# A change to a kernel

A Trainium2 kernel in Tile. Each change is traced through the code before it is run; then its result is given, and at the end why.

## The inputs

From the reference program:

~~~python
D_MODEL = 1024
BATCH = 1
SEQ = 4096
DEPTH = 1
DEC_BATCH = 8
DEC_SEQ = 8
PAST_LEN = 4096
PAGE_SIZE = 128
HEAD_DIM = 64
ATTN_HEADS = D_MODEL // 128
KV_HEADS = max(1, ATTN_HEADS // 4)
Q_PER_KV = ATTN_HEADS // KV_HEADS
ATTN_DIM = ATTN_HEADS * HEAD_DIM
KV_DIM = KV_HEADS * HEAD_DIM
WINDOW = 128
ATTN_BLOCK = WINDOW
MEM_HEADS = 4
MEM_DIM = MEM_HEADS * HEAD_DIM
N_MEM = 256
CONV_DIM = D_MODEL - ATTN_DIM - MEM_DIM
CONV_W = 3
CONV_BUF = CONV_W - 1
MIX_DIM = CONV_DIM + ATTN_DIM + MEM_DIM
IN_DIM = 4 * CONV_DIM + 2 * ATTN_DIM + 2 * KV_DIM + 2 * MEM_DIM
RMS_EPS = 1e-6
kernel_name = "hymba_conv_swa_sink_memxattn_step"
_drawn_inputs = setup_inputs
def setup_inputs(seed: int = 0) -> dict:
    key = jax.random.key(seed)
    ks = jax.random.split(key, 20)
    f32 = jnp.float32
    nrm = lambda k, shp, sc: jax.random.normal(k, shp, f32) * sc
    return {
        "x_prompt": nrm(ks[0], (BATCH, SEQ, D_MODEL), 1.0),
        "x_sample": nrm(ks[1], (DEC_BATCH, DEC_SEQ, D_MODEL), 1.0),
        "mem_prompt": nrm(ks[2], (BATCH, N_MEM, D_MODEL), 1.0),
        "cache_win_k": nrm(ks[3], (DEPTH, DEC_BATCH, WINDOW, KV_HEADS, HEAD_DIM), 1.0),
        "cache_win_v": nrm(ks[4], (DEPTH, DEC_BATCH, WINDOW, KV_HEADS, HEAD_DIM), 1.0),
        "state_conv": nrm(ks[5], (DEPTH, DEC_BATCH, CONV_BUF, CONV_DIM), 1.0),
        "cache_mem_k": nrm(ks[6], (DEPTH, DEC_BATCH, N_MEM, MEM_HEADS, HEAD_DIM), 1.0),
        "cache_mem_v": nrm(ks[7], (DEPTH, DEC_BATCH, N_MEM, MEM_HEADS, HEAD_DIM), 1.0),
        "norm_pre": 1.0 + nrm(ks[8], (DEPTH, D_MODEL), 0.05),
        "norm_post": 1.0 + nrm(ks[9], (DEPTH, D_MODEL), 0.05),
        "norm_mem": 1.0 + nrm(ks[10], (DEPTH, D_MODEL), 0.05),
        "w_in": nrm(ks[11], (DEPTH, D_MODEL, IN_DIM), D_MODEL ** -0.5),
        "conv_w": nrm(ks[12], (DEPTH, CONV_W, CONV_DIM), CONV_W ** -0.5),
        "attn_sinks": nrm(ks[13], (DEPTH, ATTN_HEADS), 0.5),
        "w_mem_kv": nrm(ks[14], (DEPTH, D_MODEL, 2 * MEM_DIM), D_MODEL ** -0.5),
        "w_out": nrm(ks[15], (DEPTH, MIX_DIM, D_MODEL), MIX_DIM ** -0.5),
    }
def setup_inputs(seed=0):
    import zlib
    import numpy as np
    out = dict(_drawn_inputs(seed))
    spreads = {}
    factors = {'attn_sinks': 8.0}
    for name, (base, spread) in spreads.items():
        noise = np.random.default_rng([zlib.crc32(name.encode()), seed]).standard_normal(out[name].shape)
        drawn = base * np.exp(spread * noise) if base else spread * noise
        out[name] = jnp.asarray(drawn.astype(out[name].dtype))
    for name, factor in factors.items():
        out[name] = (out[name] * factor).astype(out[name].dtype)
    return out
~~~

## The kernel

This version passes the check below. Parts that the changes do not touch are left out, as marked.

~~~python
from contextlib import ExitStack
import concourse.bass as bass
import concourse.tile as tile
from concourse import mybir
from concourse.masks import make_identity
from concourse._compat import with_exitstack
F32 = mybir.dt.float32
F32R = mybir.dt.float32r
U8 = mybir.dt.uint8
AF = mybir.ActivationFunctionType
ALU = mybir.AluOpType
AX = mybir.AxisListType
P = 128
D = 1024
KT = D // P
KH = KT // 2
HD = 64
NS = 64
NB = 8
NT = 4096 + NS
HW = 416
BW = 2 * HW
NBLK = NT // BW
RG = 104
RJ = BW // RG
CT = 256
# ... lines 27 to 29 left out
NEG = -3.0e38
PRODUCTS = (("A11", "B11"), ("S2", "T2"), ("A12", "B21"), ("S3", "T3"), ("S1", "T1"), ("A22", "T4"), ("S4", "B22"))
NP_ = len(PRODUCTS)
# ... lines 33 to 39 stand in the diff
def hybrid_layer(ctx: ExitStack, tc: tile.TileContext, a: dict):
    nc = tc.nc
    TE, V, S, G, DMA = nc.tensor, nc.vector, nc.scalar, nc.gpsimd, nc.sync
    const = ctx.enter_context(tc.tile_pool(name="const", bufs=1))
# ... lines 44 to 67 stand in the diff
    tp = [pool(own, f"t{n}") for n in range(3)]
    rp = [pool(own, f"r{n}") for n in range(4)]
    early = ExitStack()
    wp.append(pool(early, "w5"))
# ... lines 72 to 74 left out
    def ring(pools):
        order = list(pools)
        def next_():
            order.append(order.pop(0))
            return order[-1]
        next_.order = order
# ... lines 81 to 95 stand in the diff
        return x_of().tile([P, KH, HW], F32, tag="x", name=name)
    def store(dst, src):
        G.dma_start(dst, src)
# ... lines 99 to 109 left out
    def load_raw(key, o, queue=DMA):
        b, g, q, _ = key
# ... lines 112 to 117 left out
    def fill(key):
        split_w(key, raws.pop(key))
    def fill_sum(key):
        b, g, q, o = key
        w = split_w(key, raws[key] if o == "S2" else raws.pop(key))
        t = wd[GROUPS[g][q], o] = tc.dram_tile([P, 2, 512], F32, name=f"wd{g}_{q}{o}")
        store(t, f(w))
    def sums(b, g, q):
        r = {o: raws.pop((b, g, q, o)) for o in ("A11", "A21", "A22")}
        G.tensor_tensor(r["A22"], r["A21"], r["A22"], op=ALU.add)
        G.tensor_tensor(r["A21"], r["A11"], r["A21"], op=ALU.subtract)
        V.tensor_tensor(r["A11"], r["A22"], r["A11"], op=ALU.subtract)
        raws[b, g, q, "S1"], raws[b, g, q, "S3"], raws[b, g, q, "S2"] = r["A22"], r["A21"], r["A11"]
    def last_sum(b, g, q):
        t = raws.pop((b, g, q, "A12"))
        V.tensor_tensor(t, t, raws.pop((b, g, q, "S2")), op=ALU.subtract)
# ... lines 134 to 148 stand in the diff
        return gpre[:, kk : kk + 1]
    def x_scale(b, o):
        x, half = xs[b, o], int(o[2]) - 1
        for k in range(KH):
            V.scalar_tensor_tensor(x[:, k], x[:, k], gain_of(o, k), rows[b][:, half * HW : (half + 1) * HW], op0=ALU.mult, op1=ALU.mult)
    def x_gain(b, o):
# ... lines 155 to 157 left out
    def x_sum(b, o):
        x, y, to = {"T1": ("B12", "B11", None), "T3": ("B22", "B12", "B12"), "T2": ("B22", "T1", "B11"), "T4": ("B21", "T2", "B21")}[o]
        t = raw_x(f"x{b}{o}") if to is None else xs[b, to]
        V.tensor_tensor(t, xs[b, x], xs[b, y], op=ALU.subtract)
        xs[b, o] = t
    SLOT = {h: i for i, (_, h) in enumerate(PRODUCTS)}
    operand = {}
# ... lines 165 to 172 stand in the diff
        for k in range(KH):
# ... lines 174 to 181 stand in the diff
        if g < 0:
            queue.dma_start(t[:NS], a["x_s"])
            queue.dma_start(t[NS:RG], a["x_p"][: RG - NS, :])
# ... lines 185 to 192 left out
    def row_factors(b):
        r = factors.pop(b)
        G.tensor_scalar(r[:RG, 0:RJ], r[:RG, 0:RJ], 1.0 / D, EPS, op0=ALU.mult, op1=ALU.add)
        G.tensor_tensor(r[:RG, 0:RJ], r[:RG, 0:RJ], mhalf[:RG, 0:RJ], op=ALU.pow)
        G.dma_start(rowd[b].rearrange("(i p) -> p i", p=RG), r[:RG, 0:RJ])
    def row_spread(b, queue=DMA):
        rows[b] = rbp.tile([P, BW], F32, tag="rb", name=f"rb{b}")
        queue.dma_start(rows[b], rowd[b].partition_broadcast(P))
    def z_rows(b, z):
        z = z.rearrange("p a b n -> p a (b n)")
        w = z.shape[1]
        V.tensor_tensor(z, z, rows[b].unsqueeze(1).to_broadcast([P, w, BW]), op=ALU.mult)
    def flat(z):
# ... lines 206 to 241 stand in the diff
            us_of.append(tiny.tile([P, NB, 10], F32, tag="us", name=f"us{ct}", bufs=2))
            DMA.dma_start(us_of[ct][:, :, 0:2], a["convst"][ct])
    def finish_conv(b, ct, z1, z2):
        zc, zg, zh, zb = flat(z1[:, 0]), flat(z1[:, 1]), flat(z2[:, 0]), flat(z2[:, 1])
# ... lines 246 to 259 stand in the diff
                V.tensor_copy(ub[:, 0:2], ub_prev[ct])
            V.tensor_tensor(ub[:, 2:], zc[:, ns:], zh[:, ns:], op=ALU.mult)
            ub_prev[ct] = tiny.tile([P, 2], F32, tag=f"tail{ct}", name=f"tail{b}_{ct}", bufs=2)
# ... lines 263 to 310 stand in the diff
                if (b, g) == (0, 0):
                    continue
                s0 = at[b, g, 0]
                qs = range(len(GROUPS[g]))
                if b == 0 or (b, g) == (1, 0):
# ... lines 316 to 330 stand in the diff
                        keys = [(b, g, q, o) for q in qs]
                        if o[0] == "S":
# ... lines 333 to 354 stand in the diff
            for t, o in ((s(5, 2), "B11"), (s(5, 4), "T2"), (s(5, 4), "B21"), (s(5, 6), "T3"),
                         (at[b, 0, 0], "T1"), (at[b, 0, 1], "T4"), (at[b, 0, 2], "B22")):
                job_at(t, lambda b=b, o=o: x_split(b, o))
# ... lines 358 to 370 stand in the diff
        sink, nsink = (keep.tile([P, 8], F32, name=n) for n in ("sink", "nsink"))
        third["sink"], third["nsink"] = sink, nsink
        wmask = third["wmask"] = keep.tile([P, 2, P], U8, name="wmask")
# ... lines 374 to 377 left out
        third["pre"] = right.enter_context(tc.tile_pool(name="pre", bufs=1, side="right"))
        third["parts"] = third["pre"].tile([P, 12, CT], F32, tag="q", name="mparts").rearrange("p (a b) n -> p a b n", a=6)
        third["parts"] = third["parts"].rearrange("p a b n -> p a (b n)")
        third["mrows"] = third["pre"].tile([P, 4, P + CT], F32, tag="k", name="mrows").rearrange("p a n -> p (a n)")
        third["mem"] = mem_stack.enter_context(tc.tile_pool(name="mem", bufs=3, side="right"))
# ... lines 383 to 391 left out
        third[k] = xm, wm
# ... lines 393 to 398 left out
        S.activation(t, t, AF.Square, accum_out=mss[:, i : i + 1])
# ... lines 400 to 405 left out
            third["acc"] = [third["ps"].tile([P, 512], F32, tag="m", name=f"mem_acc{m}") for m in range(2)]
        xm, wm = third.pop(k)
        xs, wl = (third["parts"][:, 2 * (k % 3) + i].bitcast(F32R) for i in range(2))
        xs = xs.rearrange("p (a n) -> p a n", a=2)
# ... lines 410 to 414 left out
        V.tensor_tensor(wl, wm, f(wh), op=ALU.subtract)
# ... lines 416 to 419 left out
        k, xs, wh, wl = third.pop("sum")
# ... lines 421 to 427 left out
            V.tensor_scalar(o, third["acc"][m], mss[:, 2 * m : 2 * m + 1], None, op0=ALU.mult)
# ... lines 429 to 432 left out
        t = third["ps"].tile([P, 512], F32, tag="m", name="mkt").rearrange("p (j m k) -> p j m k", j=2, m=2)
# ... lines 434 to 443 left out
    def first_chunk():
        mem_stack.close()
        third["place"] = pool(right, "place", side="right").tile([P, KT, CT], F32, name="mix0")
        third["work"] = mem_stack.enter_context(tc.tile_pool(name="work", bufs=4, side="right"))
        chunk_load(0)
        chunk = chunks[0]
# ... lines 450 to 453 left out
    def plan_third():
        n0 = at[NBLK - 1, 0, 3]
        third_at = lambda n, fn: pieces_at.setdefault(n0 + n, []).append(fn)
# ... lines 457 to 464 left out
        for i in range(4):
            load_at(n0 + 2 * i, lambda i=i: mem_rows(i))
            job_at(n0 + 2 * i + 2, lambda i=i: mem_row_sums(i))
# ... lines 468 to 481 stand in the diff
    def x1_slot(s):
# ... lines 483 to 489 stand in the diff
        w, raw = x1_slot(j), wo_raw.pop(j)
        wo[k][h] = w
        S.copy(w[:, 0], raw)
        V.tensor_tensor(w[:, 1], raw, f(w[:, 0]), op=ALU.subtract)
    def product(w, h, bank, first, last, more):
# ... lines 495 to 501 stand in the diff
    def evict(p, acc, z1, z2):
        c = acc[:, : z2.shape[1], :HW]
        h = lambda z, half: z[:, :, half]
        add = lambda dst, other: V.tensor_tensor(dst, c, other, op=ALU.add)
# ... lines 506 to 546 left out
    def spare(*names):
        for n in names:
            if n[0] == "z":
                yield zp[int(n[1])].tile([P, 2, 2, HW], F32, tag="z", name="nat").rearrange("p a b n -> p (a b n)")
            else:
                yield xp[int(n[1])].tile([P, KH, HW], F32, tag="x", name="nat").rearrange("p k n -> p (k n)")
    pieces_at, ends_at, zs_of = {}, {}, {}
    chunks = {}
# ... lines 555 to 579 stand in the diff
    def step(i):
        b, g, p = steps[i]
        plain = (b, g) == (0, 0)
# ... lines 583 to 589 stand in the diff
        else:
            (wo_, xo), c, begin, end = PRODUCTS[p], "AYAYZYZ"[p], p in (0, 1, 4), True
        if begin:
            zs_of.setdefault("acc", {})[c] = accumulator(f"c{b}_{g}_{p}")
        acc = zs_of["acc"][c]
# ... lines 595 to 601 left out
        for fn in jobs[half:]:
# ... lines 603 to 607 left out
        if plain and end:
            S.copy(zs_of[b, g][p % 2 == 0][:, :, (p - 4) // 2], acc[:, :, :HW])
        elif not plain:
            evict(p, acc, *zs_of[b, g])
# ... lines 612 to 618 stand in the diff
        for o in ("A11", "A22"):
            for q in range(2):
                load_raw((0, 0, q, o), o)
            if o == "A11":
                x_load(0, "B12")
        plan_ends()
        plan_start()
# ... lines 626 to 647 stand in the diff
        psa.close()
        ps = {tag: ctx.enter_context(tc.tile_pool(name=f"ps{tag}", bufs=1 if tag == "pv" else 2, space=bass.MemoryType.PSUM))
              for tag in ("s", "t", "z", "pv")}
        vp = ctx.enter_context(tc.tile_pool(name="vp", bufs=5, side="right"))
        yp = ctx.enter_context(tc.tile_pool(name="yp", bufs=2, side="right"))
        bq = att.enter_context(tc.tile_pool(name="bq", bufs=1))
        places = {tag: att.enter_context(tc.tile_pool(name=tag, bufs=1 if tag == "yn" else 2))
                  for tag in ("sm", "p", "yn", "pt", "pv")}
        keys = att.enter_context(tc.tile_pool(name="keys", bufs=1))
        places["xpt"] = att.enter_context(tc.tile_pool(name="xpt", bufs=2))
        bp = {"k": keys, "vT": att.enter_context(tc.tile_pool(name="vT", bufs=1)), "q": bq}
        mixp = att.enter_context(tc.tile_pool(name="mixp", bufs=1))
        late = att.enter_context(tc.tile_pool(name="late", bufs=1))
        third["gpost"] = late.tile([P, D], F32, name="gpost")
        third["spare"] = late.tile([P, 2, 512], F32R, name="parts")
# ... lines 663 to 671 stand in the diff
            return third["ps"].tile([P, 512], F32, tag="m", name=name)
        if tag == "pv":
            return ps[tag].tile([P, 2, 512], F32, tag=tag, name=name)[:, 0]
        return ps[tag].tile([P, 512], F32, tag=tag, name=name)
    def work(shape, tag, name):
        if ps is None:
            return third["work"].tile(shape, F32, tag="u", name=name)
        return places[tag].tile(shape, F32, tag=tag, name=name)
    class Pipe:
        def __init__(self):
            self.waiting, self.due, self.t = [], {}, 0
        def add(self, pair):
            left, right, both = pair
            self.waiting += [(left, None), (right, both)]
        def start(self):
            values, transposes, factors = self.due.pop(self.t, ([], [], []))
            at = lambda n: self.due.setdefault(self.t + n, ([], [], []))
            if self.waiting:
                unit, both = self.waiting.pop(0)
# ... lines 691 to 700 left out
        def drain(self):
            while self.waiting or self.due:
# ... lines 703 to 710 left out
    class Chunk:
# ... lines 712 to 715 left out
        def pool(self, tag):
            return third["pre"] if self.c == 0 or self.c % 2 else bp[tag]
# ... lines 718 to 762 left out
        def cross_pair(self, j, band_values):
            c, pts = self.c, [[], []]
            def both():
# ... lines 766 to 771 left out
                gate = self.mix[:, 2 + j, :]
                V.tensor_tensor(gate, gate, o, op=ALU.mult)
            return *(self.cross_unit(2 * j + hh, pts[hh]) for hh in range(2)), both
        def cross_unit(self, h, pts):
# ... lines 776 to 782 stand in the diff
                    TE.matmul(s[:, i, :], q[:, i * P : i * P + P], third["mk"][:, part, h, :], start=part == 0, stop=part == 1)
            V.tensor_reduce(mx[:, :nb], s, axis=AX.X, op=ALU.max)
            V.tensor_scalar(nm[:, :nb], mx[:, :nb], -SCALE, None, op0=ALU.mult)
# ... lines 786 to 825 left out
        def window_unit(self, i, kvh, steps):
# ... lines 827 to 829 left out
            for half in range(2):
                s = psum("s", f"ws{b}_{kvh}_{half}")
                s3 = s.rearrange("p (h k) -> p h k", h=2)
                for hh in range(2):
                    for part in range(2):
                        TE.matmul(s3[:, hh, :], self.q[:, 4 + 2 * (2 * half + hh) + kvh, i * P : i * P + P],
# ... lines 836 to 854 stand in the diff
            yield 1
            t = psum("t", f"wt{b}_{kvh}")
# ... lines 857 to 869 left out
    def chunk_load(c):
        if c < NCH:
            chunks[c] = Chunk(c)
            chunks[c].load_queries() if c == 2 else chunks[c].load_keys()
            chunks[c].load_keys() if c == 2 else chunks[c].load_queries()
    def transpose_to(dst, srcs, name):
        t = psum("t", name)
        off = 0
        for s_, r in srcs:
# ... lines 879 to 884 stand in the diff
        km, (p, on, pt) = big[:, 0:8].rearrange("p (a b) n -> p a b n", a=2), (big[:, i] for i in (8, 9, 10))
        qb = big[:, 11].rearrange("p (j b c) -> p j b c", j=2, b=nb)
        vm = (mixp, yp)[bh].tile([P, KT, CT], F32, tag="mix", name=f"svm{bh}", bufs=1).rearrange("p (a b) n -> p a b n", a=2)
# ... lines 888 to 898 left out
        s = psum("s", f"sms{bh}")[:, :256]
        for b in range(nb):
# ... lines 901 to 907 stand in the diff
        V.reciprocal(rd[:, 0:1], den[:, 0:1])
        V.tensor_scalar(p, p, rd[:, 0:1], None, op0=ALU.mult)
# ... lines 910 to 933 left out
    def sample_window():
        keys = bp["k"].tile([P, 4, P + CT], F32, tag="k", name="skc").rearrange("p a n -> p (a n)")
# ... lines 936 to 957 left out
        sm = [sms[i // 2][:, i % 2] for i in range(4)]
# ... lines 959 to 968 left out
        for half, s3 in enumerate(both):
            for i in range(2):
                pr = 2 * half + i
# ... lines 972 to 990 stand in the diff
        yield
        pt = work([P, 512], "pt", "swpt")
        transpose_to(pt, [(sm[i][:, 0:P], P) for i in range(4)], "swt0")
# ... lines 994 to 999 left out
        TE.matmul(o, vn, ptn, start=True, stop=False)
# ... lines 1001 to 1013 left out
    class Block:
# ... lines 1015 to 1020 left out
        def split(self):
# ... lines 1022 to 1032 left out
            V.tensor_tensor(lo, src, f(hi), op=ALU.subtract)
            self.hl = [hi, lo]
        def run(self, last, start, split, starts):
# ... lines 1036 to 1042 stand in the diff
                    split()
                acc = psum("z", f"y{b}_{p}")[:, : c1 - c0]
                j, passes = 0, 3 if m == P else 2
                for k in range(KT):
                    if k in starts:
                        start()
                    for l, r in ((0, 0), (1, 0), (0, 1)) if m == P else ((0, 0), (0, 1)):
                        TE.matmul(acc, self.hl[l][:, k], wo[k][c0 // 512][:, r, c0 % 512 : c0 % 512 + c1 - c0], start=j == 0, stop=j == passes * KT - 1)
                        j += 1
                if m < P:
                    S.copy(yn[:m, c0:c1], acc[m : 2 * m])
                    V.tensor_tensor(acc[:m], acc[:m], yn[:m, c0:c1], op=ALU.add)
                end = last and p == 2
                if not end:
                    V.tensor_tensor(yn[:m, c0:c1], acc[:m], gpost[:m, c0:c1], op=ALU.mult)
                S.activation((psum("t", "sq") if end else acc)[:m, : c1 - c0], acc[:m], AF.Square, scale=float(D) ** -0.5, accum_out=st[:m, p : p + 1])
                if last and p == 1:
                    V.tensor_tensor(st[:m, 0:1], st[:m, 0:1], st[:m, 1:2], op=ALU.add)
            p = len(parts) - 1
            V.tensor_scalar(st[:m, 3:4], st[:m, 0:1], st[:m, p : p + 1], EPS, op0=ALU.add, op1=ALU.add)
            G.tensor_tensor(st[:m, 3:4], st[:m, 3:4], mhalf[:m, 0:1], op=ALU.pow)
            if last:
                V.tensor_tensor(yn[:m, 768:D], acc[:m], gpost[:m, 768:D], op=ALU.mult)
            for cs in (slice(0, 512), slice(512, D)) if last else (slice(0, D),):
                V.scalar_tensor_tensor(self.xr[:m, cs], yn[:m, cs], st[:m, 3:4], self.xr[:m, cs], op0=ALU.mult, op1=ALU.add)
                DMA.dma_start(dst[:, cs], self.xr[:m, cs])
# ... lines 1069 to 1090 left out
    def run(i, start, starts=(2, 6)):
        def split():
            if i + 1 < len(blocks) and blocks[i + 1].b != 32:
                blocks[i + 1].split()
        if i != 1:
            split()
        if i + 2 < len(blocks):
            blocks[i + 2].load()
        if blocks[i].b == 32:
            blocks[i].split()
        blocks[i].run(i == len(blocks) - 1, start, split if i == 1 else lambda: None, starts)
    stages = [sample_mem(0), sample_mem(1), sample_window()]
    sample_at = {}
    for i, quarters in enumerate(((1, 3, 5, 7, 9), (8, 11, 13, 15, 16), (0, 8, 10, 12))):
        for n in quarters:
            sample_at.setdefault(n, []).append(stages[i])
# ... lines 1107 to 1112 stand in the diff
    for i in range(31):
        run(i, late_start if i >= 26 else start, (0, 2, 4, 6) if i < 2 else (2, 6))
    for stage in stages:
        for _ in stage:
# ... lines 1117 to 1135 left out
    cols = []
    cat = np.arange
    for ct in range(2):
# ... lines 1139 to 1212 left out
~~~

## The check

Each version is built for the chip and then run in the instruction-level simulator with its race detector on. The run must end, and the outputs must be finite and agree with the reference within bounds. A version can fail by a data race, a semaphore race, a deadlock, NaN or inf, wrong values, a read of memory that it has not written, or a refusal by the build. The simulator fills memory that was never written with NaN and refuses most reads of bytes that still belong to an earlier tile. Tile gives a tile its slot at its first write; tiles of one tag take their slots in the order in which the code first writes them, while other ready work may be reordered; a deadlock over slots is found when the kernel is built.

## Change 1, to the kernel above

~~~diff
--- before.py
+++ after.py
@@ -33,7 +33,9 @@
 PLAIN = (("A21", "B11"), ("A11", "B11"), ("A21", "B12"), ("A11", "B12"), ("A22", "B21"), ("A12", "B21"), ("A22", "B22"), ("A12", "B22"))
 GROUPS = (((14, 15), (16, 17)), ((0, 1), (2, 3)), ((4, 5), (6, 7)), ((18, 19), (20, 21)), ((12, 13),), ((8, 9), (10, 11)))
 NG = len(GROUPS)
-XS = 2 * KH * HW
+XR = 448
+XS = KH * XR
+UNSCALED = 2
 def f(ap):
     return ap.bitcast(F32)
 @with_exitstack
@@ -44,24 +46,20 @@
     tiny = ctx.enter_context(tc.tile_pool(name="tiny", bufs=3))
     gpre = const.tile([P, KT], F32, name="gpre")
     S.dma_start(gpre, a["gpre"])
-    ident = const.tile([P, P], F32, name="ident")
-    make_identity(nc, ident)
     mhalf = const.tile([P, 8], F32, name="mhalf")
     G.memset(mhalf, -0.5)
     gmem = const.tile([P, KT], F32, name="gmem")
     convw = const.tile([P, 2, 3], F32, name="convw")
     mss = const.tile([P, 4], F32, name="mss")
-    zs = const.tile([P, 14, NS], F32, name="zs")
-    mix_s = const.tile([P, 8, NS], F32, name="mix_s")
     rowd = [tc.dram_tile([BW], F32, name=f"rowd{b}") for b in range(NBLK)]
     qd = tc.dram_tile([2, 7, P, NT], F32R, name="qd")
     vd = tc.dram_tile([P, NT], F32, name="vd")
     md = tc.dram_tile([KT, P, NT], F32, name="md")
     gd = tc.dram_tile([D], F32, name="gd")
     pool = lambda where, name, bufs=1, **k: where.enter_context(tc.tile_pool(name=name, bufs=bufs, **k))
-    x1 = pool(ctx, "x1").tile([P, 6 * XS], F32R, name="x1")
+    x1 = pool(ctx, "x1").tile([P, 11 * XS], F32R, name="x1")
     x2 = ExitStack()
-    x6 = pool(x2, "x2").tile([P, XS], F32R, name="x2")
+    x6 = pool(x2, "x2").tile([P, 3 * XS], F32R, name="x2")
     own = ExitStack()
     zp = [pool(own, f"z{n}") for n in range(3)]
     wp = [pool(own, f"w{n}") for n in range(5)]
@@ -81,15 +79,24 @@
         return next_
     z_of, w_of, t_of, r_of, x_of = (ring(pools) for pools in (zp, wp, tp, rp, xp))
     def slot(i):
-        return (x6[:, :] if i == 6 else x1[:, i * XS : (i + 1) * XS]).rearrange("p (a k n) -> p a k n", a=2, k=KH)
+        places = [x1[:, n * XS : (n + 1) * XS] for n in range(11)] + [x6[:, n * XS : (n + 1) * XS] for n in range(3)]
+        return [t.rearrange("p (k n) -> p k n", k=KH)[:, :, :HW] for t in places[2 * i : 2 * i + 2]]
     psa = ExitStack()
     banks = {"c": pool(psa, "c", 4, space=bass.MemoryType.PSUM)}
     def accumulator(name):
         return banks["c"].tile([P, 2, 512], F32, tag="c", name=name)
     def z_tile(name):
         return z_of().tile([P, 2, 2, HW], F32, tag="z", name=name)
-    def temp(name):
-        return t_of().tile([P, 2 + BW], F32, tag="t", name=name)
+    def temp(name, conv=None):
+        if conv == 1:
+            t_of.order.remove(tp[2])
+            t_of.order.append(tp[2])
+            where = tp[2]
+        else:
+            where = t_of()
+            while conv == 0 and where is tp[2]:
+                where = t_of()
+        return where.tile([P, BW + (64 if where is tp[2] else 0)], F32, tag="t", name=name)
     def raw_w(name):
         return r_of().tile([P, 512], F32, tag="r", name=name)
     def raw_x(name):
@@ -134,15 +141,16 @@
         raws[b, g, q, "S4"] = t
     rows, nat, factors = {}, {}, {}
     xs = {}
-    def x_load(b, o, parts=KH):
+    def x_load(b, o, k0=0, k1=KH):
         kh, g0 = int(o[1]) - 1, (2 * b + int(o[2]) - 1) * HW
-        t = xs[b, o] = raw_x(f"x{b}{o}")
+        if k0 == 0:
+            xs[b, o] = raw_x(f"x{b}{o}")
+        t = xs[b, o]
         g = g0
         while g < g0 + HW:
             src, off, n = (a["xt0"], g, 320) if g < 320 else (a["xt"][(g - 320) // 384], (g - 320) % 384, 384)
             w = min(n - off, g0 + HW - g)
-            for k in range(0, KH, parts):
-                DMA.dma_start(t[:, k : k + parts, g - g0 : g - g0 + w], src[:, KH * kh + k : KH * kh + k + parts, off : off + w])
+            DMA.dma_start(t[:, k0:k1, g - g0 : g - g0 + w], src[:, KH * kh + k0 : KH * kh + k1, off : off + w])
             g += w
     def gain_of(o, k):
         kk = KH * (int(o[1]) - 1) + k
@@ -165,8 +173,8 @@
     def x_split(b, o, at=None):
         x, s = xs[b, o], slot(SLOT[o] if at is None else at)
         operand[o] = s
-        S.copy(s[:, 0], x)
-        V.tensor_tensor(s[:, 1], x, f(s[:, 0]), op=ALU.subtract)
+        S.copy(s[0], x)
+        V.tensor_tensor(s[1], x, f(s[0]), op=ALU.subtract)
     def x_split_gain(b, o, meanwhile):
         x, s = xs[b, o], slot(SLOT[o])
         operand[o] = s
@@ -174,8 +182,8 @@
             if k == 1:
                 meanwhile()
             g = gain_of(o, k)
-            S.mul(s[:, 0, k], x[:, k], g)
-            V.scalar_tensor_tensor(s[:, 1, k], x[:, k], g, f(s[:, 0, k]), op0=ALU.mult, op1=ALU.subtract)
+            S.mul(s[0][:, k], x[:, k], g)
+            V.scalar_tensor_tensor(s[1][:, k], x[:, k], g, f(s[0][:, k]), op0=ALU.mult, op1=ALU.subtract)
     def row_load(j, t=None, queue=DMA):
         t = nat[j] = (raw_x(f"nat{j}").rearrange("p k n -> p (k n)") if t is None else t)[:, :D]
         g = RG * j - NS
@@ -206,36 +214,43 @@
         return z.rearrange("p a n -> p (a n)")
     def tokens(b):
         return slice(BW * b, BW * (b + 1))
-    def finish_parts(b, z, idx, zsi):
+    def finish_parts(b, z, idx):
         z = flat(z)
-        if b == 0:
-            S.copy(zs[:, zsi, :], z[:, :NS])
-        if idx == 0 and b == NBLK - 1:
-            kl = temp("kl")
-            S.copy(kl[:, :P], z[:, BW - P :])
-            store(a["o_kp"], kl[:, :P])
-        hi = temp(f"zh{b}_{idx}")[:, :BW].bitcast(F32R)
-        S.copy(hi, z)
-        lo = z.bitcast(F32R)
-        V.tensor_tensor(lo, z, f(hi), op=ALU.subtract)
-        store(f(qd[0, idx, :, tokens(b)]), f(hi))
-        store(f(qd[1, idx, :, tokens(b)]), f(lo))
+        made = []
+        def round_():
+            if idx == 0 and b == NBLK - 1:
+                kl = temp("kl")
+                S.copy(kl[:, :P], z[:, BW - P :])
+                store(a["o_kp"], kl[:, :P])
+            hi = temp(f"zh{b}_{idx}")[:, :BW].bitcast(F32R)
+            made.append(hi)
+            S.copy(hi, z)
+            store(f(qd[0, idx, :, tokens(b)]), f(hi))
+        def rest():
+            lo = z.bitcast(F32R)
+            V.tensor_tensor(lo, z, f(made[0]), op=ALU.subtract)
+            store(f(qd[1, idx, :, tokens(b)]), f(lo))
+        return round_, rest
     def finish_v(b, z):
-        t = temp(f"v{b}")[:, :BW]
-        S.copy(t, flat(z))
-        if b == 0:
-            S.copy(zs[:, 5, :], t[:, :NS])
-        if b == NBLK - 1:
-            store(a["o_vp"], t[:, BW - P :])
-        store(vd[:, tokens(b)], t)
-    def finish_gate(b, z, idx, zsi):
+        def copy():
+            t = temp(f"v{b}")[:, :BW]
+            S.copy(t, flat(z))
+            if b == NBLK - 1:
+                store(a["o_vp"], t[:, BW - P :])
+            store(vd[:, tokens(b)], t)
+        return copy, lambda: None
+    def finish_gate(b, z, idx):
         z = flat(z)
-        th = temp(f"th{b}_{idx}")[:, :BW]
-        S.activation(th, z, AF.Tanh, scale=0.5)
-        V.scalar_tensor_tensor(th, th, 1.0, z, op0=ALU.add, op1=ALU.mult)
-        if b == 0:
-            V.tensor_copy(zs[:, zsi, :], th[:, :NS])
-        store(md[idx, :, tokens(b)], th)
+        made = []
+        def tanh():
+            th = temp(f"th{b}_{idx}")[:, :BW]
+            made.append(th)
+            S.activation(th, z, AF.Tanh, scale=0.5)
+        def gate():
+            th = made[0]
+            V.scalar_tensor_tensor(th, th, 1.0, z, op0=ALU.add, op1=ALU.mult)
+            store(md[idx, :, tokens(b)], th)
+        return tanh, gate
     ub_prev, us_of = [None, None], []
     def us_load():
         for ct in range(2):
@@ -246,14 +261,15 @@
         n, ns = BW, NS if b == 0 else 0
         m = n - ns
         own_ = {}
-        def gate():
-            th = temp(f"cth{b}_{ct}")[:, :BW]
+        def tanh():
+            th = own_["th"] = temp(f"cth{b}_{ct}", 0)[:, :BW]
             S.activation(th, zg, AF.Tanh, scale=0.5)
-            ub = own_["ub"] = temp(f"ub{b}_{ct}")[:, : 2 + m]
+        def product():
+            ub = own_["ub"] = temp(f"ub{b}_{ct}", 1)[:, : 2 + m]
             if ns:
                 us = us_of[ct]
                 V.memset(ub[:, 0:2], 0.0)
-                G.tensor_tensor(us[:, :, 2:10], zc[:, :ns].rearrange("p (b t) -> p b t", b=NB),
+                V.tensor_tensor(us[:, :, 2:10], zc[:, :ns].rearrange("p (b t) -> p b t", b=NB),
                                 zh[:, :ns].rearrange("p (b t) -> p b t", b=NB), op=ALU.mult)
                 store(a["o_convs"][ct], us[:, :, 8:10])
             else:
@@ -263,48 +279,44 @@
             V.tensor_copy(ub_prev[ct], ub[:, m : m + 2])
             if b == NBLK - 1:
                 store(a["o_convp"][ct], ub_prev[ct])
-            V.scalar_tensor_tensor(zg, th, 1.0, zg, op0=ALU.add, op1=ALU.mult)
+            V.scalar_tensor_tensor(zg, own_["th"], 1.0, zg, op0=ALU.add, op1=ALU.mult)
             V.scalar_tensor_tensor(zg, zb, 0.5, zg, op0=ALU.mult, op1=ALU.mult)
+            S.mul(zc[:, ns:], ub[:, 0:m], convw[:, ct, 0:1])
         def taps():
             ub, acc = own_["ub"], zc
             if ns:
                 us = us_of[ct]
-                dst, t = (x[:, :ns].rearrange("p (b t) -> p b t", b=NB) for x in (acc, zh))
+                dst, t = (x[:, :ns].rearrange("p (b t) -> p b t", b=NB) for x in (acc, own_["th"]))
                 G.tensor_scalar(dst, us[:, :, 0:8], convw[:, ct, 0:1], None, op0=ALU.mult)
                 for i in (1, 2):
                     G.tensor_scalar(t, us[:, :, i : i + 8], convw[:, ct, i : i + 1], None, op0=ALU.mult)
                     G.tensor_tensor(dst, dst, t, op=ALU.add)
-            S.mul(acc[:, ns:], ub[:, 0:m], convw[:, ct, 0:1])
             for i in (1, 2):
                 V.scalar_tensor_tensor(acc[:, ns:], ub[:, i : i + m], convw[:, ct, i : i + 1], acc[:, ns:], op0=ALU.mult, op1=ALU.add)
-        def end():
-            acc = zc
-            V.tensor_tensor(acc[:, ns:], acc[:, ns:], zg[:, ns:], op=ALU.mult)
-            if ns:
-                G.tensor_tensor(mix_s[:, ct, :], acc[:, :ns], zg[:, :ns], op=ALU.mult)
-            store(md[ct, :, BW * b + ns : BW * b + n], acc[:, ns:])
-        return [gate, taps, end]
+            V.tensor_tensor(acc, acc, zg, op=ALU.mult)
+            store(md[ct, :, tokens(b)], acc)
+        return tanh, product, taps
     def finish(b, g, second, z):
         jobs = []
         for qi, pair in enumerate(GROUPS[g]):
             ct, zq = pair[second], z[:, qi]
             if ct == 13:
-                jobs.append(lambda zq=zq: finish_v(b, zq))
+                jobs.append(finish_v(b, zq))
             elif ct in (8, 9, 14, 15, 16, 17):
-                idx, zsi = (ct - 6, ct + 4) if ct < 12 else (ct - 10, ct - 8)
-                jobs.append(lambda zq=zq, idx=idx, zsi=zsi: finish_gate(b, zq, idx, zsi))
+                jobs.append(finish_gate(b, zq, ct - 6 if ct < 12 else ct - 10))
             else:
-                idx, zsi = (0, 4) if ct == 12 else (ct - 9, ct) if ct < 12 else (ct - 15, ct - 18)
-                jobs.append(lambda zq=zq, idx=idx, zsi=zsi: finish_parts(b, zq, idx, zsi))
-        return jobs
+                jobs.append(finish_parts(b, zq, 0 if ct == 12 else ct - 9 if ct < 12 else ct - 15))
+        return [[jobs_[k] for jobs_ in jobs] for k in range(2)]
     steps = [(0, 0, p) for p in range(len(PLAIN))]
     steps += [(b, g, p) for b in range(NBLK) for g in range(NG) for p in range(NP_) if (b, g) != (0, 0)]
     at = {s: i for i, s in enumerate(steps)}
-    loads, jobs_at = {}, {}
+    loads, jobs_at, fills_at = {}, {}, {}
     def load_at(t, fn):
         loads.setdefault(t, []).append(fn)
     def job_at(t, *fns):
         jobs_at.setdefault(t, []).extend(fns)
+    def fill_at(t, *fns):
+        fills_at.setdefault(t, []).extend(fns)
     def plan_weights():
         for b in range(NBLK):
             for g in range(NG):
@@ -316,15 +328,14 @@
                     for t, o in ((s0 - 5, "A11"), (s0 - 4, "A21"), (s0 - 3, "A22"), (s0 - 2, "A12")):
                         load_at(t, lambda o=o, b=b, g=g, qs=qs: [load_raw((b, g, q, o), o) for q in qs])
                     key = lambda o, b=b, g=g, qs=qs: [(b, g, q, o) for q in qs]
-                    job_at(s0 - 2, *(lambda k=k: split_keep(k) for k in key("A11")))
-                    job_at(s0 - 1, *(lambda b=b, g=g, q=q: sums(b, g, q) for q in qs))
-                    job_at(s0 - 1, *(lambda k=k: fill_sum(k) for k in key("S2")))
-                    job_at(s0, *(lambda k=k: split_keep(k) for k in key("A12")), *(lambda b=b, g=g, q=q: last_sum(b, g, q) for q in qs))
+                    fill_at(s0 - 2, *(lambda k=k: split_keep(k) for k in key("A11")), *(lambda b=b, g=g, q=q: sums(b, g, q) for q in qs))
+                    fill_at(s0 - 1, *(lambda k=k: fill_sum(k) for k in key("S2")))
+                    fill_at(s0, *(lambda k=k: split_keep(k) for k in key("A12")), *(lambda b=b, g=g, q=q: last_sum(b, g, q) for q in qs))
                     load_at(s0 + 1, lambda b=b, g=g, qs=qs: [load_raw((b, g, q, "A22"), "A22") for q in qs])
-                    job_at(s0 + 1, *(lambda k=k: fill_sum(k) for k in key("S3")))
-                    job_at(s0 + 2, *(lambda k=k: fill_sum(k) for k in key("S1")))
-                    job_at(s0 + 3, *(lambda k=k: fill(k) for k in key("A22")))
-                    job_at(s0 + 4, *(lambda k=k: fill_sum(k) for k in key("S4")))
+                    fill_at(s0 + 1, *(lambda k=k: fill_sum(k) for k in key("S3")))
+                    fill_at(s0 + 2, *(lambda k=k: fill_sum(k) for k in key("S1")))
+                    fill_at(s0 + 3, *(lambda k=k: fill(k) for k in key("A22")))
+                    fill_at(s0 + 4, *(lambda k=k: fill_sum(k) for k in key("S4")))
                 else:
                     for p, (o, _) in enumerate(PRODUCTS):
                         u = s0 + p
@@ -333,22 +344,24 @@
                             load_at(u - 2, lambda keys=keys: [load_split(k) for k in keys])
                         else:
                             load_at(u - 4, lambda keys=keys, o=o: [load_raw(k, o) for k in keys])
-                            job_at(u - 2, *(lambda k=k: fill(k) for k in keys))
+                            fill_at(u - 2, *(lambda k=k: fill(k) for k in keys))
     def split_keep(key):
         split_w(key, raws[key])
     def plan_tokens():
         for b in range(1, NBLK):
             s = lambda g, p: at[b - 1, g, p]
             for i in range(RJ):
-                t = s(2, 0) + i
+                t = s(2, 0) - (3 if b > 1 else 0) + i
                 load_at(t, lambda i=i, b=b: row_load(RJ * b + i))
                 job_at(t + 1, lambda i=i, b=b: row_square(RJ * b + i))
-            job_at(s(3, 2), lambda b=b: row_factors(b))
-            load_at(s(3, 4), lambda b=b: row_spread(b))
+            factors_at, spread_at = (s(2, 6), s(3, 2)) if b >= UNSCALED else (s(3, 2), at[b, 0, 4])
+            job_at(factors_at, lambda b=b: row_factors(b))
+            load_at(spread_at, lambda b=b: row_spread(b))
             for i, o in enumerate(("B11", "B12", "B22", "B21")):
-                load_at(s(3, 1 + i), lambda b=b, o=o: x_load(b, o))
-            for t, o in ((s(3, 6), "B11"), (s(4, 1), "B12"), (s(4, 3), "B22"), (s(4, 5), "B21")):
-                job_at(t, lambda b=b, o=o: x_scale(b, o))
+                for k in range(2):
+                    load_at(s(2, 6) + 2 * i + k + (2 if b == 1 else 0), lambda b=b, o=o, k=k: x_load(b, o, 2 * k, 2 * k + 2))
+            for t, o in ((s(3, 4), "B11"), (s(3, 6), "B12"), (s(4, 2), "B22"), (s(4, 5), "B21")):
+                job_at(t, lambda b=b, o=o: (x_scale if b >= UNSCALED else x_gain)(b, o))
             sums_ = {(5, 0): "T1", (5, 1): "T3", (5, 3): "T2", (5, 5): "T4"}
             for (g, p), o in sums_.items():
                 job_at(s(g, p), lambda b=b, o=o: x_sum(b, o))
@@ -358,13 +371,18 @@
     right = ctx.enter_context(ExitStack())
     mem_stack = ExitStack()
     third = {}
+    ident = tiny2 = None
     def third_banks():
         psa.close()
         banks["c"] = pool(psa, "c3", 3, space=bass.MemoryType.PSUM)
         third["ps"] = pool(psa, "psm", 2, space=bass.MemoryType.PSUM)
     def third_start():
+        nonlocal ident, tiny2
         early.close()
+        tiny2 = right.enter_context(tc.tile_pool(name="tiny2", bufs=3, side="right"))
         keep = right.enter_context(tc.tile_pool(name="memkv", bufs=1, side="right"))
+        ident = keep.tile([P, P], F32, name="ident")
+        make_identity(nc, ident)
         third["mk"] = keep.tile([P, 2, 4, 256], F32R, name="mk")
         third["mkv"] = keep.tile([P, 2, 512], F32, name="mkv")
         third["vt"] = keep.tile([P, P], F32, name="vt")
@@ -468,14 +486,16 @@
         job_at(n0 + 9, mem_rms)
         job_at(n0 + 10, mem_out)
         third_at(11, mem_keys)
-        load_at(n0 + 12, first_chunk)
+        load_at(n0 + 11, first_chunk)
         for n in range(21):
-            third_at(13 + n, lambda: third["chunk"].pop(0)())
-        load_at(n0 + 34, lambda: chunk_load(1))
+            third_at(14 + n * 4 // 5, lambda: third["chunk"].pop(0)())
+        load_at(n0 + 31, lambda: chunk_load(1))
         end = at[NBLK - 1, NG - 1, 0]
-        for p, js in enumerate(((), (0, 1), (2, 3), (4, 5), (6, 7, 8), (9, 10, 11, 12), (13,), (14, 15))):
+        for p, js in ((-1, (0, 1)), (0, (2, 3)), (3, (4, 5, 6, 7)), (4, (8, 9, 10, 11)), (6, (12, 13, 14, 15))):
             for j in js:
-                load_at(end + p - 2, lambda j=j: wo_load(j))
+                load_at(end + p, lambda j=j: wo_load(j))
+        for p, js in enumerate(((), (0, 1), (2, 3), (), (4, 5), (6, 7, 8), (9, 10, 11), (12, 13, 14, 15))):
+            for j in js:
                 job_at(end + p, lambda j=j: wo_split(j))
         job_at(end + 6, lambda: blocks[0].split())
     wo, wo_raw = [[None, None] for _ in range(KT)], {}
@@ -483,7 +503,7 @@
         return x1[:, 1024 * s : 1024 * (s + 1)].rearrange("p (a n) -> p a n", a=2)
     def wo_load(j):
         h, k = divmod(j, KT)
-        wo_raw[j] = raw_w(f"wor{j}") if j < 4 else third["work"].tile([P, 512], F32, tag="u", name=f"wor{j}")
+        wo_raw[j] = raw_w(f"wor{j}") if j < 4 or 8 <= j < 12 else third["work"].tile([P, 512], F32, tag="u", name=f"wor{j}")
         DMA.dma_start(wo_raw[j], a["w_out"][k][:, 512 * h : 512 * h + 512])
     def wo_split(j):
         h, k = divmod(j, KT)
@@ -495,7 +515,7 @@
         i = 0
         for k in range(KH):
             ks = slice(k * P, (k + 1) * P)
-            for l, r in ((w[:, 0, ks], h[:, 0, k]), (w[:, 0, ks], h[:, 1, k]), (w[:, 1, ks], h[:, 0, k])):
+            for l, r in ((w[:, 0, ks], h[0][:, k]), (w[:, 0, ks], h[1][:, k]), (w[:, 1, ks], h[0][:, k])):
                 TE.matmul(bank[:, :HW], l, r, start=first and i == 0, stop=last and i == 3 * KH - 1,
                           skip_group_check=more)
                 i += 1
@@ -555,25 +575,30 @@
     def plan_ends():
         for b in range(NBLK):
             for g in range(NG):
-                n = at[0, 1, 0] if (b, g) == (0, 0) else at[b, g, NP_ - 1] + 1
+                n = at[0, 1, 0] if (b, g) == (0, 0) else at[b, g, NP_ - 1]
                 z = lambda which, b=b, g=g: zs_of[b, g][which]
-                scale = lambda which: [lambda b=b, z=z: z_rows(b, z(which))] if b == 0 else []
-                done = lambda which, b=b, g=g, z=z: [lambda: [fn() for fn in finish(b, g, which, z(which))]]
+                scale = lambda which: [lambda b=b, z=z: z_rows(b, z(which))] if b < UNSCALED else []
                 if g in (1, 2):
                     conv = {}
                     def make(b=b, g=g, z=z, conv=conv):
                         conv["jobs"] = finish_conv(b, g - 1, z(0), z(1))
                     run = lambda k, conv=conv: lambda: conv["jobs"][k]()
-                    if b == 0:
-                        front_at(n - 1, *scale(1))
-                    front_at(n, *scale(0), make, run(0))
-                    front_at(n + 1, run(1), run(2))
-                elif (b, g) == (0, 0):
-                    front_at(n, *scale(1), *done(1))
-                    front_at(n + 1, *scale(0), *done(0))
+                    front_at(n, *scale(1))
+                    front_at(n + 1, *scale(0), make)
+                    back_at(n + 1, run(0))
+                    front_at(n + 2, run(1))
+                    front_at(n + 3, run(2))
                 else:
-                    front_at(n - 1, *scale(1), *done(1))
-                    front_at(n, *scale(0), *done(0))
+                    for k, which in enumerate((1, 0)):
+                        made = []
+                        make = lambda made=made, b=b, g=g, which=which, z=z: made.extend(finish(b, g, which, z(which)))
+                        run = lambda j, made=made: lambda: [fn() for fn in made[j]]
+                        front_at(n + k, *scale(which), make)
+                        back_at(n + k, run(0))
+                        front_at(n + k + 1, run(1))
+    back = {}
+    def back_at(t, *fns):
+        back.setdefault(t, []).extend(fns)
     first = {}
     def front_at(t, *fns):
         first.setdefault(t, []).extend(fns)
@@ -583,7 +608,7 @@
         for fn in loads.pop(i, ()):
             fn()
         qs = range(len(GROUPS[g]))
-        jobs = [*first.pop(i, ()), *jobs_at.pop(i, ())]
+        jobs = [*fills_at.pop(i, ()), *first.pop(i, ()), *back.pop(i, ()), *jobs_at.pop(i, ())]
         half = (len(jobs) + 1) // 2
         if plain:
             (wo_, xo), c, begin, end = PLAIN[p], p % 4, p < 4, p >= 4
@@ -612,7 +637,8 @@
         for fn in ends_at.pop(i, ()):
             fn()
     def input_projection():
-        x_load(0, "B11", 2)
+        x_load(0, "B11", 0, 2)
+        x_load(0, "B11", 2, 4)
         for q in range(2):
             load_raw((0, 0, q, "A21"), "A21", S)
         S.mul(tiny.tile([P, 8], F32, tag="mx", name="table"), mhalf, 1.0)
@@ -626,22 +652,25 @@
         plan_weights()
         plan_tokens()
         plan_third()
-        idle = accumulator("idle")
+        idle, ones = accumulator("idle"), wp[4].tile([P, 2, 512], F32, tag="w", name="ones")[:, 0, :P]
+        G.memset(ones, 1.0)
         for _ in range(9):
-            TE.matmul(idle[:, 0, :P], ident, ident, start=True, stop=True)
+            TE.matmul(idle[:, 0, :P], ones, ones, start=True, stop=True)
         x_split_gain(0, "B11", lambda: fill((0, 0, 0, "A21")))
         fill((0, 0, 1, "A21"))
         for i in range(len(steps)):
             step(i)
         n = len(steps)
-        for fn in (*loads.pop(n, ()), *first.pop(n, ()), *jobs_at.pop(n, ())):
-            fn()
-        assert not (loads or first or jobs_at or pieces_at or ends_at), (loads.keys(), first.keys(), jobs_at.keys(), pieces_at.keys(), ends_at.keys())
+        for i in (n, n + 1):
+            for plan in (loads, fills_at, first, back, jobs_at):
+                for fn in plan.pop(i, ()):
+                    fn()
+        assert not any((loads, fills_at, first, back, jobs_at, pieces_at, ends_at))
     in_order = ExitStack()
     in_order.enter_context(tc.manual_schedule(engines={mybir.EngineType.PE, mybir.EngineType.DVE, mybir.EngineType.SP,
                                                        mybir.EngineType.Activation, mybir.EngineType.Pool}))
     def open_attention():
-        nonlocal ps, mixp, places, vp, bp, bq, yp
+        nonlocal ps, mixp, places, vp, bp, bq, yp, zs, mix_s
         own.close()
         x2.close()
         mem_stack.close()
@@ -663,9 +692,10 @@
         DMA.dma_start(third["gpost"], a["gpost"].partition_broadcast(P))
         third["neg"] = late.tile([P, 4, 192], F32, name="sneg")
         third["scol"] = late.tile([P, 2], F32, name="scol")
+        zs, mix_s = late.tile([P, 14, NS], F32, name="zs"), late.tile([P, 8, NS], F32, name="mix_s")
         DMA.dma_start(third["neg"], a["smask"])
         DMA.dma_start(third["scol"][:, 0:1], a["sinkcol"])
-    ps = mixp = places = vp = bp = bq = yp = None
+    ps = mixp = places = vp = bp = bq = yp = zs = mix_s = None
     att = ctx.enter_context(ExitStack())
     def psum(tag, name):
         if ps is None:
@@ -776,7 +806,7 @@
             c, nb = self.c, CT // P
             q = self.q[:, h]
             p = work([P, nb, 256], "p", f"xp{c}_{h}")
-            mx, nm, den, rd = (tiny.tile([P, 4], F32, tag=n, name=f"x{n}{c}_{h}") for n in ("mx", "nm", "den", "rd"))
+            mx, nm, den, rd = (tiny2.tile([P, 4], F32, tag=n, name=f"x{n}{c}_{h}") for n in ("mx", "nm", "den", "rd"))
             s = psum("s", f"xs{c}_{h}").rearrange("p (b k) -> p b k", b=nb)
             for i in range(nb):
                 for part in range(2):
@@ -836,19 +866,19 @@
                                   self.kst[:, 2 * kvh + part, i * P : i * P + 2 * P], start=part == 0, stop=part == 1)
                 S.copy(sm[:, 2 * half : 2 * half + 2, :], s3[:, :, P : 2 * P])
                 V.copy_predicated(sm[:, 2 * half : 2 * half + 2, :], third["wmask"], third["negs"] if first else s3[:, :, 0:P])
-            mx = tiny.tile([P, 4], F32, tag="mx", name=f"wmx{b}_{kvh}")
+            mx = tiny2.tile([P, 4], F32, tag="mx", name=f"wmx{b}_{kvh}")
             V.tensor_reduce(mx, sm, axis=AX.X, op=ALU.max)
-            nm = tiny.tile([P, 4], F32, tag="nm", name=f"wnm{b}_{kvh}")
+            nm = tiny2.tile([P, 4], F32, tag="nm", name=f"wnm{b}_{kvh}")
             V.scalar_tensor_tensor(nm, mx, -SCALE, third["nsink"][:, 4 * kvh : 4 * kvh + 4], op0=ALU.mult, op1=ALU.min)
-            es = tiny.tile([P, 4], F32, tag="es", name=f"wes{b}_{kvh}")
+            es = tiny2.tile([P, 4], F32, tag="es", name=f"wes{b}_{kvh}")
             V.tensor_tensor(es, nm, third["sink"][:, 4 * kvh : 4 * kvh + 4], op=ALU.add)
             S.activation(es, es, AF.Exp)
-            den = tiny.tile([P, 4], F32, tag="den", name=f"wden{b}_{kvh}")
+            den = tiny2.tile([P, 4], F32, tag="den", name=f"wden{b}_{kvh}")
             for hh in range(4):
                 S.activation(sm[:, hh, :], sm[:, hh, :], AF.Exp, bias=nm[:, hh : hh + 1], scale=SCALE,
                              accum_out=den[:, hh : hh + 1])
             V.tensor_tensor(den, den, es, op=ALU.add)
-            rd = tiny.tile([P, 4], F32, tag="rd", name=f"wrd{b}_{kvh}")
+            rd = tiny2.tile([P, 4], F32, tag="rd", name=f"wrd{b}_{kvh}")
             V.reciprocal(rd, den)
             V.tensor_tensor(sm, sm, rd.unsqueeze(2).to_broadcast([P, 4, P]), op=ALU.mult)
             yield 1
@@ -879,6 +909,18 @@
             TE.transpose(t[:r, off : off + P], s_, ident)
             off += P
         S.copy(dst, t[: srcs[0][1], :off])
+    def sample_tokens():
+        lo = work([P, 4, P], "sm", "zs_lo").rearrange("p a n -> p (a n)")[:, : 7 * NS].rearrange("p (a n) -> p a n", n=NS)
+        cols = lambda x: x[:, :, :NS].rearrange("j p n -> p j n")
+        for part, (q, k, m) in enumerate(((zs[:, 0:4], zs[:, 4:5], zs[:, 10:12]), (lo[:, 0:4], lo[:, 4:5], lo[:, 5:7]))):
+            for dst, j0, j1 in ((q, 3, 7), (k, 0, 1), (m, 1, 3)):
+                DMA.dma_start(dst, cols(f(qd[part, j0:j1])))
+        DMA.dma_start(zs[:, 5], vd[:, :NS])
+        DMA.dma_start(zs[:, 6:10], cols(md[4:8]))
+        DMA.dma_start(zs[:, 12:14], cols(md[2:4]))
+        DMA.dma_start(mix_s[:, 0:2], cols(md[0:2]))
+        V.tensor_tensor(zs[:, 0:5], zs[:, 0:5], lo[:, 0:5], op=ALU.add)
+        V.tensor_tensor(zs[:, 10:12], zs[:, 10:12], lo[:, 5:7], op=ALU.add)
     def sample_mem(bh):
         nb = NB // 2
         big = (bq, third["pre"])[bh].tile([P, 12, CT], F32, tag="q", name=f"sq{bh}")
@@ -901,7 +943,7 @@
             for j in range(2):
                 TE.matmul(s[32 * b : 32 * b + 32, :], qb[:, j, b, :], km[:, j, b, :], start=j == 0, stop=j == 1,
                           tile_position=(0, 32 * b))
-        mx, nm, den, rd = (tiny.tile([P, 4], F32, tag=n, name=f"sm{n}{bh}") for n in ("mx", "nm", "den", "rd"))
+        mx, nm, den, rd = (tiny2.tile([P, 4], F32, tag=n, name=f"sm{n}{bh}") for n in ("mx", "nm", "den", "rd"))
         V.tensor_reduce(mx[:, 0:1], s, axis=AX.X, op=ALU.max)
         V.tensor_scalar(nm[:, 0:1], mx[:, 0:1], -SCALE, None, op0=ALU.mult)
         S.activation(p, s, AF.Exp, bias=nm[:, 0:1], scale=SCALE, accum_out=den[:, 0:1])
@@ -972,19 +1014,19 @@
                 tc.keep_in_program_order(TE.matmul(s3[:, i, P:192], qb[:, 2 * pr : 2 * pr + 2, :].rearrange("p b c -> p (b c)"),
                                                    zs[:, 4, :], start=True, stop=True))
             S.copy(sms[half], s3[:, :, 0:192])
-        mx = tiny.tile([P, 4], F32, tag="mx", name="swmx")
+        mx = tiny2.tile([P, 4], F32, tag="mx", name="swmx")
         for half in range(2):
             V.copy_predicated(sms[half], msk[:, 2 * half : 2 * half + 2], neg[:, 2 * half : 2 * half + 2])
             V.tensor_reduce(mx[:, 2 * half : 2 * half + 2], sms[half], axis=AX.X, op=ALU.max)
-        nm = tiny.tile([P, 4], F32, tag="nm", name="swnm")
+        nm = tiny2.tile([P, 4], F32, tag="nm", name="swnm")
         V.tensor_scalar(nm, mx, -SCALE, scol[:, 1:2], op0=ALU.mult, op1=ALU.min)
-        es = tiny.tile([P, 4], F32, tag="es", name="swes")
+        es = tiny2.tile([P, 4], F32, tag="es", name="swes")
         S.activation(es, nm, AF.Exp, bias=scol[:, 0:1])
-        den = tiny.tile([P, 4], F32, tag="den", name="swden")
+        den = tiny2.tile([P, 4], F32, tag="den", name="swden")
         for i in range(4):
             S.activation(sm[i], sm[i], AF.Exp, bias=nm[:, i : i + 1], scale=SCALE, accum_out=den[:, i : i + 1])
         V.tensor_tensor(den, den, es, op=ALU.add)
-        rd = tiny.tile([P, 4], F32, tag="rd", name="swrd")
+        rd = tiny2.tile([P, 4], F32, tag="rd", name="swrd")
         V.reciprocal(rd, den)
         for i in range(4):
             V.tensor_scalar(sm[i], sm[i], rd[:, i : i + 1], None, op0=ALU.mult)
@@ -1036,7 +1078,7 @@
             b, m = self.b, self.m
             yn = work([P, D], "yn", f"yn{b}")
             dst = a["o_ys"] if b == 32 else a["o_yp"][b * P : (b + 1) * P, :]
-            st = tiny.tile([P, 4], F32, tag="ms", name=f"yst{b}")
+            st = tiny2.tile([P, 4], F32, tag="ms", name=f"yst{b}")
             parts = [(0, 512), (512, 768), (768, D)] if last else [(0, 512), (512, D)]
             for p, (c0, c1) in enumerate(parts):
                 if p == 1:
@@ -1107,6 +1149,8 @@
     quarter = [0]
     def late_start():
         start()
+        if quarter[0] == 0:
+            sample_tokens()
         for stage in sample_at.get(quarter[0], ()):
             next(stage, None)
         quarter[0] += 1
~~~

### Trace

1. Hunks in order.
   - `XR = 448`, `XS = 1792`. `x1` is 11·XS and `x2` is 3·XS; `ident`, `zs`, `mix_s` leave `const`. `slot` returns two views.
   - `temp` gets `conv`, and only `tp[2]` is 896 wide.
   - `x_load` takes a k range; `x_split`, `x_split_gain` and `product` use the list form.
   - `finish_parts`, `finish_v` and `finish_gate` become two-stage. The conv finish becomes tanh, product, taps, and `md[ct]` now stores the sample tokens too.
   - `fills_at` is added, `sums` moves to s0-2, token plans move, and `UNSCALED = 2`.
   - `ident` and `tiny2` are made in `third_start`; `first_chunk`, pieces, `wo_load` and `wo_split` are retimed.
   - `plan_ends` is restaged with `back`, the warm-up uses `ones`, and the tail runs n and n+1.
   - `zs`, `mix_s` move to `late`; `sample_tokens` is added and stat tiles move to `tiny2`.

2. Slots. Slot i is places 2i and 2i+1. Slot 0 is x1[0:3584], slot 1 is x1[3584:7168], and slot 4 ends at 17920. Slot 5 is x1[17920:19712] plus the first third of `x2`; slot 6 is the other two thirds. That makes 14 places for indices 0 to 6. `h[0][:, k]` is [P, 416] with unit step, so the matmul operand is the same data as before. Slots stay disjoint.

3. Does `wo_split` overwrite live operands? It writes x1[1024j : 1024j+1024]. At end+1, j=0,1 cover 0..2047 in slot 0, last used by product 0. At end+2, j=2,3 reach 4095 in slot 1, used by product 1. At end+5, j=6..8 reach 9215 in slot 2 (product 2). At end+6, j=9..11 reach 12287 in slot 3 (product 3). At end+7, j=12..15 reach 16383 in slot 4 (product 4). Each is issued after its product, so the dependency points backwards.

4. Raw tiles for `wo`. Four `rp` pools: j=0,1 load at end-1, j=2,3 at end, A22 of the last group at end+1, j=8..11 at end+4. Splits of 0,1 are at end+1 and of 2,3 at end+2, and A22's fill is at end+3, so the four at end+4 meet pools whose readers are already issued. The `u` tag has four slots: j=4..7 load at end+3, after the last chunk piece at n0+30 = end-2. j=12..15 load at end+6, after splits 4,5 (end+4) and 6,7 (end+5). No cycle.

5. `temp`. For conv, `th` takes `tp[0]` or `tp[1]`, while `ub` forces `tp[2]`; 2+m is 834 for b>0, within 896. Tanh is at (g+1,0), product at (g+1,1), taps at (g+1,2). Could another `temp` claim `th` between? Group 0 ends at (1,1), or (1,2) for the plain group; groups 1 and 2 tanh at (2,0) and (3,0); group 3 first calls `temp` at (3,6). None falls between. For ordinary groups, at n+1 the `first` list runs stage two of half 1 before `back` takes temps for half 0, so a third and then a reused pool are safe.

6. The z tiles. Three pools, two tiles a group. Taps now hold z1 to (g+1,2), where the old code finished at (g+1,1). Would the next group's second z wait on an instruction behind it on the in-order VectorE? The `evict` body is left out. z2's last readers are `zh` and `zb` in `product` at (g+1,1), issued before that step's `evict`. The sample scratch in taps moved from `zh` to `own_["th"]`, and the sample product moved to VectorE, so z2 is indeed free there. z1's pool would then be needed only by a group later if z2 is taken first; the ring order is not printed. No printed line shows a cycle.

7. Conv values. `S.mul(zc[:, ns:], ub...)` comes after the product that reads `zc[:, ns:]`, and the sample product reads `zc[:, :ns]` before GpSimd overwrites it in taps. Then all of `acc` is multiplied by `zg`, which covers all 832 columns. GpSimd touches only SBUF here, as the Trainium skill's GPSIMD page requires.

8. `UNSCALED`. For b=1, `x_gain` replaces `x_scale`, and z is multiplied by `rows[1]`. The spread is at (1,0,4) and the first `z_rows(1)` at (1,0,6). For b=2, `rows[2]` loads at (1,3,2) and is read at (1,3,4), while `rows[1]` lives to (2,0,0). Is a second `rb` slot there? Earlier `rows[1]` was loaded at (0,3,4) and read at (0,3,6), with `rows[0]` live to (1,0,0), so two were already needed at once. For b≥2, row squares run to (2,5) and factors at (2,6); for b=1, squares end at (3,1) and factors run at (3,2).

9. x loads. For b=1, B11 completes at (3,2) and is used at (3,4); B12 completes at (3,4), used (3,6); B22 at (3,6), used (4,2); B21 at (4,1), used (4,5). Later blocks are two steps earlier. No operand is read half loaded.

10. Fills. `sums` at s0-2 reads A11, A21, A22 loaded at s0-5 to s0-3, after `split_keep` of A11 in the same list. `last_sum` pops "S2" at s0, after `fill_sum` S2 at s0-1. `ones` is memset over its full [P, P] before the nine matmuls.

11. Sample data. The q index 3:7 fills zs 0:4, 0:1 fills 4, 1:3 fills 10:12; `md` 4:8 fills 6:10 and 2:4 fills 12:14, matching ct-15, ct-9, ct-6 and ct-10. All 14 rows are written. High plus low restores the value. `lo` is 448 of 512 columns. Its `sm` slot of two could block if two window tiles waited on later VectorE work. `start()` handles one unit, and the printed window unit yields 1 before its transposes, so about one tile should be alive; the `Pipe` body is partly unseen.

12. `first_chunk` at n0+11 now runs before `mem_keys` in that step, since loads come first. The printed part of `mem_keys` takes only PSUM; its body is left out, so use of the closed `mem` pool cannot be shown. `ident` is made in `third_start`, ahead of transposes. Tail: group (4,5) needs n and n+1, both run, `first` before `back`.

13. Space in the third phase: `const` -6144, `x1` -1024, `x2` +8192, `keep` +512, t pools about +160; the stat tags mostly move. Growth is about 1.7 KB, and the total cannot be formed.

14. No printed line produces a fault. The riskiest access is the z reuse under later conv taps, closed on z2's side by `own_["th"]` replacing `zh`; residual risks are space, `mem_keys`, and slot order. The forecast is a pass.

Verdict before the run: it passes the check (chance of passing: 73 in 100).

### Result

The version passed the check. It also gave the right result on a Trainium2 chip.

## Why change 1 passed

A near version deadlocked:

~~~text
DeadlockException: Deadlock detected!
Tile ub0_1_1235 (needed by I-1236, InstMemset from kernel.py::264) is waiting for a slot of tag 't' of pool 't2' (bufs=1); all of that tag's slots are held by cth0_1_1188.
Tile wr0_4_0A22_1335 (needed by I-1336, InstDMACopy from kernel.py::113) is waiting for a slot of tag 'r' of pool 'r0' (bufs=1); all of that tag's slots are held by wr0_3_0A22_1026.
If the tiles on a line above must be live at the same time, raise bufs= for their tag or give some of them another tag.
  line 1229, in kernel: with _tile.TileContext(nc) as tc:
~~~

From that version to this one:

~~~diff
--- before.py
+++ after.py
@@ -88,6 +88,13 @@
     def z_tile(name):
         return z_of().tile([P, 2, 2, HW], F32, tag="z", name=name)
-    def temp(name, ub=False):
-        where = tp[2] if ub else t_of()
+    def temp(name, conv=None):
+        if conv == 1:
+            t_of.order.remove(tp[2])
+            t_of.order.append(tp[2])
+            where = tp[2]
+        else:
+            where = t_of()
+            while conv == 0 and where is tp[2]:
+                where = t_of()
         return where.tile([P, BW + (64 if where is tp[2] else 0)], F32, tag="t", name=name)
     def raw_w(name):
@@ -256,8 +263,8 @@
         own_ = {}
         def tanh():
-            th = own_["th"] = temp(f"cth{b}_{ct}")[:, :BW]
+            th = own_["th"] = temp(f"cth{b}_{ct}", 0)[:, :BW]
             S.activation(th, zg, AF.Tanh, scale=0.5)
         def product():
-            ub = own_["ub"] = temp(f"ub{b}_{ct}", True)[:, : 2 + m]
+            ub = own_["ub"] = temp(f"ub{b}_{ct}", 1)[:, : 2 + m]
             if ns:
                 us = us_of[ct]
~~~

The place most easily broken is the single-buffer `t` pool choice. The conv finish keeps two temps alive at once: `own_["th"]`, made in `tanh`, is still read in `product` by `V.scalar_tensor_tensor(zg, own_["th"], 1.0, zg, ...)` (and, for block 0, as scratch in `taps`), while `ub` must sit in `tp[2]`, the only pool with the extra 64 columns.

In the near version `tanh` used `temp(f"cth{b}_{ct}")`, which took whatever pool the ring gave. The message shows the outcome: `ub0_1` waits for a slot of pool `t2`, "held by cth0_1_1188". The first write of `ub`, the memset, comes before the `V.scalar_tensor_tensor` that reads `cth0_1` on the in-order VectorE, so with one slot neither can proceed. The second line of the message, `wr0_4_0A22` waiting on pool `r0`, is likely a consequence of work queued behind that wait.

Here `temp(f"cth{b}_{ct}", 0)` runs `while conv == 0 and where is tp[2]: where = t_of()`, so `th` never takes `tp[2]`; `temp(f"ub{b}_{ct}", 1)` takes `tp[2]` and moves it to the end of `t_of.order`, so the ring hands it out last. The rule, that a tile waits for its slot until the holder's last access, comes from the message and the code's `bufs=1` pools.

The trace in hindsight. The forecast was right. Step 5 decided it: it found that conv `th` takes `tp[0]` or `tp[1]` and `ub` takes `tp[2]`, but did not name the deadlock this prevents, and step 14 put the greatest risk on the z tiles instead. The times in step 5 hold, with group 2's tanh at (3,0), its `ub` taken at (3,1) and group 3's first `temp` call at (3,6). Step 6 (eviction, z ring), step 11 (`Pipe`), step 12 (`mem_keys`) and step 13 (total space) rested on left-out lines; the pass settles those doubts for the build and the simulator, and the chip result shows right values there.

To carry over. When a rotation over single-buffer pools gains a tile that must take one fixed pool, check that no tile whose later read is held behind that tile's first write on an in-order engine can have been given the same pool.
